# A change to a kernel

A Trainium2 kernel in Tile. Each change is traced through the code before it is run; then its result is given, and at the end why.

## The inputs

From the reference program:

~~~python
D_MODEL = 1024
BATCH = 1
SEQ = 256
DEPTH = 2
HEAD_DIM = 64
MIX_WIDTH = D_MODEL
DIFF_WIDTH = MIX_WIDTH // 2
DIFF_HEADS = DIFF_WIDTH // (2 * HEAD_DIM)
SWA_WIDTH = MIX_WIDTH - DIFF_WIDTH
SWA_Q_HEADS = SWA_WIDTH // HEAD_DIM
SWA_KV_HEADS = 2
SWA_GROUP = SWA_Q_HEADS // SWA_KV_HEADS
WINDOW = 128
BLOCK = 128
D_FF = ((8 * D_MODEL // 3 + 127) // 128) * 128
ROPE_THETA = 10000.0
ALPHA = (2.0 * DEPTH) ** 0.25
BETA = (8.0 * DEPTH) ** -0.25
LN_EPS = 1e-5
RMS_EPS = 1e-5
DQ = DIFF_HEADS * 2 * HEAD_DIM
DK = DIFF_HEADS * 2 * HEAD_DIM
DV = DIFF_HEADS * 2 * HEAD_DIM
SQ = SWA_Q_HEADS * HEAD_DIM
SK = SWA_KV_HEADS * HEAD_DIM
SV = SWA_KV_HEADS * HEAD_DIM
IN_COLS = DQ + DK + DV + SQ + SK + SV
kernel_name = "hymba_diffattn_swa_macaron_deepnorm_encoder"
_drawn_inputs = setup_inputs
def setup_inputs(seed: int = 0) -> dict:
    key = jax.random.key(seed)
    ks = jax.random.split(key, 14)
    f32 = jnp.float32
    x = jax.random.normal(ks[0], (BATCH, SEQ, D_MODEL), f32)
    positions = jnp.broadcast_to(jnp.arange(SEQ, dtype=jnp.int32)[None, :], (BATCH, SEQ))
    col_scale = jnp.concatenate([
        jnp.ones((DQ + DK,), f32), jnp.full((DV,), BETA, f32),
        jnp.ones((SQ + SK,), f32), jnp.full((SV,), BETA, f32)])
    w_in = jax.random.normal(ks[1], (DEPTH, D_MODEL, IN_COLS), f32) * (D_MODEL ** -0.5) * col_scale
    w_out = jax.random.normal(ks[2], (DEPTH, MIX_WIDTH, D_MODEL), f32) * (MIX_WIDTH ** -0.5) * BETA
    diff_lambda = jax.random.normal(ks[3], (DEPTH, 4, HEAD_DIM), f32) * 0.1
    diff_subln_g = 1.0 + 0.02 * jax.random.normal(ks[4], (DEPTH, 2 * HEAD_DIM), f32)
    swa_sink = 0.5 * jax.random.normal(ks[5], (DEPTH, SWA_Q_HEADS), f32)
    ffn1_w_in = jax.random.normal(ks[6], (DEPTH, D_MODEL, 2 * D_FF), f32) * (D_MODEL ** -0.5)
    ffn1_w_out = jax.random.normal(ks[7], (DEPTH, D_FF, D_MODEL), f32) * (D_FF ** -0.5) * BETA
    ffn2_w_in = jax.random.normal(ks[8], (DEPTH, D_MODEL, 2 * D_FF), f32) * (D_MODEL ** -0.5)
    ffn2_w_out = jax.random.normal(ks[9], (DEPTH, D_FF, D_MODEL), f32) * (D_FF ** -0.5) * BETA
    ln_g = 1.0 + 0.02 * jax.random.normal(ks[10], (DEPTH, 3, D_MODEL), f32)
    ln_b = 0.02 * jax.random.normal(ks[11], (DEPTH, 3, D_MODEL), f32)
    return {"x": x, "positions": positions, "w_in": w_in, "w_out": w_out,
            "diff_lambda": diff_lambda, "diff_subln_g": diff_subln_g, "swa_sink": swa_sink,
            "ffn1_w_in": ffn1_w_in, "ffn1_w_out": ffn1_w_out,
            "ffn2_w_in": ffn2_w_in, "ffn2_w_out": ffn2_w_out,
            "ln_g": ln_g, "ln_b": ln_b}
def setup_inputs(seed=0):
    import zlib
    import numpy as np
    out = dict(_drawn_inputs(seed))
    spreads = {}
    factors = {'diff_lambda': 5.643, 'diff_subln_g': 8.0, 'swa_sink': 8.0}
    for name, (base, spread) in spreads.items():
        noise = np.random.default_rng([zlib.crc32(name.encode()), seed]).standard_normal(out[name].shape)
        drawn = base * np.exp(spread * noise) if base else spread * noise
        out[name] = __import__('jax').numpy.asarray(drawn.astype(out[name].dtype))
    for name, factor in factors.items():
        out[name] = (out[name] * factor).astype(out[name].dtype)
    return out
~~~

## The kernel

This version passes the check below.

~~~python
import math
from contextlib import ExitStack
import concourse.bass as bass
import concourse.tile as tile
from concourse import mybir
from concourse.masks import make_identity
from concourse._compat import with_exitstack
F32 = mybir.dt.float32
F32R = mybir.dt.float32r
BF16 = mybir.dt.bfloat16
I32 = mybir.dt.int32
AF = mybir.ActivationFunctionType
ALU = mybir.AluOpType
AX = mybir.AxisListType
PSUM = bass.MemoryType.PSUM
PE = mybir.EngineType.PE
ACT = mybir.EngineType.Activation
DVE = mybir.EngineType.DVE
P = 128
SEQ = 256
D = 1024
KT = D // P
DFF = 2816
JT = DFF // P
DEPTH = 2
HD = 64
ALPHA = (2.0 * DEPTH) ** 0.25
LN_EPS = 1e-5
RMS_EPS = 1e-5
SCALE = HD ** -0.5
NEG = -(2.0 ** 100)
MAGIC = 1.5 * 2.0 ** 23
TAIL = 6
SPLIT = 3
TCUT = 2
LOOK = 8
NB = 4
LATER = 100
WARM = 9
STR = (1, 2, 3, 4, 5, 6, 7, 8)
MIX = 14
ORDER = """
P dq 0 2; P dk 0 1; P dq 0 1; P dk 0 2; X; P dq 0 1; P dk 0 1; P dk 1 1; P dq 1 1; P dk 1 1; P dq 1 1; P dk 1 1;
P dq 1 1; P dk 1 1; P dv 1 1; P sk 0 2; P dq 1 1; P sk 1 1; T dk 0; T dq 0; P sk 1 2; P sk 0 1; T dk 1; P sq 1
1; P sk 0 1; S d 0; S d 0; T dq 1; P sk 1 1; P dv 1 1; P sq 0 1; P dv 0 1; P dv 1 1; P sq 0 1; P dv 1 1; S d 1;
S d 1; T sk 0; P sq 0 2; A 0 0; T sk 1; P dv 0 3; A 0 1; T sq 0; V 0; S s 0; A 1 0; S s 0; A 1 1; G; P sq 1 2; Y
0; P sq 1 1; V 1; O 0 2; T sq 1; O 0 2; B 0 0; S s 1; B 0 1; Y 1; W 0 0; W 0 1; S s 1; O 1 1; O 0 1; O 1 1; O 0
3; B 1 0; B 1 1; W 1 0; W 1 1; O 1 2; Z; O 1 4
"""
class Weights:
    def __init__(self, tc, pool, tmp, srcs):
        self.tc, self.nc, self.pool, self.tmp, self.srcs = tc, tc.nc, pool, tmp, srcs
        self.made = []
    def _halves(self, i, raw, nm=""):
        nc = self.nc
        n = raw.shape[-1]
        tag, bufs = ("", LOOK + 1) if n == 1024 else ("f", 2)
        wh = self.pool.tile([P, n], F32R, tag="wh" + tag, name=f"wh{i}{nm}", bufs=bufs)
        wl = self.pool.tile([P, n], F32R, tag="wl" + tag, name=f"wl{i}{nm}", bufs=bufs)
        nc.scalar.copy(wh, raw)
        with self.tc.high_priority(-LATER):
            nc.vector.tensor_tensor(wl, raw, wh.bitcast(F32), ALU.subtract)
        return [tuple(w[:, c : c + 512] for w in (wh, wl)) for c in range(0, n, 512)]
    def _make_pair(self, i):
        dv = self.nc.vector
        kind = self.srcs[i][0]
        a, b = slice(0, 512), slice(512, 1024)
        if kind == "Sb":
            r0, r1, ta = (self.pool.tile([P, 1024], F32, tag="raw", name=f"raw{i}{c}", bufs=5) for c in "abt")
            for r, src in zip((r0, r1), self.srcs[i][1:]):
                self.nc.sync.dma_start(r, src)
            self.pair = r0, r1, ta
            with self.tc.high_priority(-LATER // 2):
                dv.tensor_tensor(ta[:, a], r0[:, b], r0[:, a], ALU.subtract)
                dv.tensor_tensor(ta[:, b], r0[:, b], r1[:, b], ALU.add)
            self.made.append(self._halves(i, r1, "b"))
        elif kind == "St":
            r0, r1, ta = self.pair
            t4 = self.tmp.tile([P, 512], F32, tag="tmp", name=f"t4_{i}")
            with self.tc.high_priority(-LATER // 2):
                dv.tensor_tensor(r0[:, b], r1[:, b], ta[:, a], ALU.add)
                dv.tensor_tensor(t4, r1[:, a], r0[:, b], ALU.subtract)
            self.pair = r0, t4
            self.made.append(self._halves(i, ta, "t"))
        else:
            r0, t4 = self.pair
            self.made.append(self._halves(i, r0, "a") + self._halves(i, t4, "f"))
    def _make(self, i):
        nc = self.nc
        if isinstance(self.srcs[i][0], str) and self.srcs[i][0] != "A":
            return self._make_pair(i)
        by_dma = isinstance(self.srcs[i], tuple) and self.srcs[i][0] == "A"
        raw = self.pool.tile([P, 1024], F32, tag="raw", name=f"raw{i}", bufs=5)
        wh = self.pool.tile([P, 1024], F32R, tag="wh", name=f"wh{i}", bufs=LOOK + 1)
        wl = self.pool.tile([P, 1024], F32R, tag="wl", name=f"wl{i}", bufs=LOOK + 1)
        n = 512 if i < 3 else 1024
        src = self.srcs[i]
        if by_dma:
            nc.sync.dma_start(raw, src[1])
            nc.scalar.copy(wh, raw)
            nc.scalar.mul(wl, wh.bitcast(F32), -1.0)
            nc.gpsimd.dma_start(wl, src[1], accum_op=ALU.add)
            self.made.append((wh, wl))
            return
        rows = src if isinstance(src, tuple) else (src,)
        for c in range(0, 1024, n):
            s = slice(c, c + n)
            for q, r in enumerate(rows):
                h = P // len(rows)
                (nc.sync if i or c else nc.scalar).dma_start(raw[q * h : (q + 1) * h, s], r[:, s])
            with self.tc.high_priority(0 if i < 3 else -LATER):
                nc.scalar.copy(wh[:, s], raw[:, s])
                nc.vector.tensor_tensor(wl[:, s], raw[:, s], wh[:, s].bitcast(F32), ALU.subtract)
        self.made.append((wh, wl))
    def upto(self, n):
        while len(self.made) < min(n, len(self.srcs)):
            self._make(len(self.made))
    def get(self, i):
        self.upto(i + LOOK + 1)
        return self.made[i]
@with_exitstack
def encoder_kernel(
    ctx: ExitStack,
    tc: tile.TileContext,
    x_tok: bass.AP,
    x_tr: bass.AP,
    pos: bass.AP,
    inv: bass.AP,
    f1_b: bass.AP,
    f1_in: bass.AP,
    f1_out: bass.AP,
    m_in: bass.AP,
    m_in2: bass.AP,
    m_out: bass.AP,
    f2_b: bass.AP,
    f2_in: bass.AP,
    f2_out: bass.AP,
    lam_v: bass.AP,
    sub_g: bass.AP,
    sink: bass.AP,
    ln_g: bass.AP,
    ln_b: bass.AP,
    out: bass.AP,
):
    nc = tc.nc
    ctx.enter_context(tc.manual_schedule(engines={PE}))
    cp = ctx.enter_context(tc.tile_pool(name="cp", bufs=1))
    wp = ctx.enter_context(tc.tile_pool(name="wp", bufs=1))
    gp = ctx.enter_context(tc.tile_pool(name="gp", bufs=11))
    xp = ctx.enter_context(tc.tile_pool(name="xp", bufs=5))
    tp = ctx.enter_context(tc.tile_pool(name="tp", bufs=9))
    sp = ctx.enter_context(tc.tile_pool(name="sp", bufs=4))
    ps = ctx.enter_context(tc.tile_pool(name="ps", bufs=8, space=PSUM))
    mm = nc.tensor.matmul
    dv = nc.vector
    tail = [k for k in range(JT) if k // 2 not in STR]
    assert len(tail) == TAIL and len(STR) == JT - MIX
    def ffn_rows(b, w_in, w_out):
        row = lambda k: w_out[k * P : (k + 1) * P, :]
        rows = [b[k] for k in range(KT)]
        for j in range(NB, JT):
            cols = [w_in[j - NB, s] for s in range(2)]
            if j < MIX:
                rows += cols
            else:
                q = STR[j - MIX]
                rows += [("Sb", row(2 * q), row(2 * q + 1)), ("St",), cols[0], ("Sa",), ("A", cols[1]) if (j - MIX) % 2 == 0 else cols[1]]
        return rows + [row(k) for k in tail]
    srcs = []
    for l in range(DEPTH):
        srcs += ffn_rows(f1_b[l], f1_in[l], f1_out[l])
        for c in range(3):
            srcs += [m_in[l, c, q] for q in range(4)]
        srcs += [m_in2[l, q] for q in range(2)]
        srcs += [m_in[l, 3, q] for q in range(4)]
        srcs += [m_out[l, k * P : (k + 1) * P, :] for k in range(KT // 2)]
        srcs += [tuple(m_out[l, 512 + 256 * v + HD * n : 512 + 256 * v + HD * (n + 1), :] for v in range(2))
                 for n in range(KT // 2)]
        srcs += ffn_rows(f2_b[l], f2_in[l], f2_out[l])
    W = Weights(tc, wp, tp, srcs)
    wi = 0
    xx = cp.tile([P, KT, 2, 2, P], F32R, name="xx")
    warm = cp.tile([P, 1], F32, name="warm")
    nc.gpsimd.memset(warm, 0.0)
    nc.scalar.activation(warm, warm, AF.Silu)
    one = nc.const_aps.tensor
    wps = ps.tile([P, 512], F32, tag="b", name="wps")
    for _ in range(WARM):
        mm(wps, one(1.0, [P, P], BF16), one(1.0, [P, 512], BF16), start=True, stop=True)
    def load_xt(k0, k1):
        k = slice(k0, k1)
        xr = tp.tile([P, 2, k1 - k0, P], F32, tag="tmp", name=f"xr{k0}")
        nc.sync.dma_start(xr, x_tr[:, :, k, :])
        xv = xr.rearrange("p t k c -> p k t c")
        dv.tensor_copy(xx[:, k, 0], xv)
        dv.tensor_tensor(xx[:, k, 1], xv, xx[:, k, 0].bitcast(F32), ALU.subtract)
    for k0, k1 in ((0, 1), (1, 2), (2, 4), (4, 6), (6, 8)):
        load_xt(k0, k1)
        W.upto(k1)
    x = []
    def load_x():
        for t in range(2):
            xt = xp.tile([P, D], F32, tag="x", name=f"x_in{t}")
            nc.sync.dma_start(xt, x_tok[t * P : (t + 1) * P, :])
            x.append(xt)
    ident = cp.tile([P, P], F32, name="ident")
    make_identity(nc, ident)
    mask = cp.tile([P, 3, P], F32, name="mask")
    nc.gpsimd.memset(mask, 0.0)
    nc.gpsimd.affine_select(out=mask[:, 2, :], in_=mask[:, 2, :], compare_op=ALU.is_ge, fill=NEG,
                            base=0, pattern=[[-1, P]], channel_multiplier=1)
    nc.gpsimd.affine_select(out=mask[:, 0, :], in_=mask[:, 0, :], compare_op=ALU.is_ge, fill=NEG,
                            base=0, pattern=[[1, P]], channel_multiplier=-1)
    mask = mask.rearrange("p a b -> p (a b)")
    mhalf = cp.tile([P, 4], F32, name="mhalf")
    nc.gpsimd.memset(mhalf, -0.5)
    pos_i = cp.tile([P, 2], I32, name="pos_i")
    inv_t = cp.tile([P, 32], F32, name="inv_t")
    cos_t = cp.tile([P, 2, 2, HD], F32, name="cos_t")
    sin_t = cp.tile([P, 2, 2, HD], F32, name="sin_t")
    def rotary():
        nc.sync.dma_start(pos_i, pos)
        nc.sync.dma_start(inv_t, inv.partition_broadcast(P))
        pos_f = cp.tile([P, 2], F32, name="pos_f")
        dv.tensor_copy(pos_f, pos_i)
        rt = tp.tile([P, 7, 2, 32], F32, tag="tmp", name="rt")
        a, d2, d1, d0, n, th, r = (rt[:, i] for i in range(7))
        for t in range(2):
            dv.tensor_scalar(a[:, t, :], inv_t, pos_f[:, t : t + 1], None, ALU.mult)
        def rnd(o, i, f):
            dv.tensor_scalar(o, i, f, MAGIC, ALU.mult, ALU.add)
            dv.tensor_scalar(o, o, MAGIC, None, ALU.subtract)
        def fma(o, i, f, b):
            dv.scalar_tensor_tensor(o, i, f, b, ALU.mult, ALU.add)
        two_pi = 2.0 * math.pi
        def parts(v, e):
            hi = round(v * 2.0 ** e) / 2.0 ** e
            return hi, v - hi
        ds = ((d2, 24), (d1, 17), (d0, 10))
        rho = {}
        for d, e in ds:
            rnd(d, a, 2.0 ** -e)
            fma(a, d, -(2.0 ** e), a)
            rho[e] = _centred(e)
        fma(th, d2, rho[24], a)
        fma(th, d1, rho[17], th)
        fma(th, d0, rho[10], th)
        rnd(n, th, 1.0 / two_pi)
        pa, pb = parts(two_pi, 13)
        fma(r, n, -pa, a)
        for d, e in ds:
            fma(r, d, parts(rho[e], 13)[0], r)
        fma(r, n, -pb, r)
        for d, e in ds:
            fma(r, d, parts(rho[e], 13)[1], r)
        lim = 3.1415925
        dv.tensor_scalar(r, r, lim, -lim, ALU.min, ALU.max)
        dv.tensor_scalar(a, r, -1.0, None, ALU.mult)
        dv.tensor_tensor(a, a, r, ALU.max)
        dv.tensor_scalar(a, a, -1.0, math.pi / 2, ALU.mult, ALU.add)
        nc.scalar.activation(sin_t[:, 1, :, 32:64], r, AF.Sin)
        nc.scalar.activation(cos_t[:, 1, :, 0:32], a, AF.Sin)
        dv.tensor_copy(cos_t[:, 1, :, 32:64], cos_t[:, 1, :, 0:32])
        dv.tensor_scalar(sin_t[:, 1, :, 0:32], sin_t[:, 1, :, 32:64], -1.0, None, ALU.mult)
        for tab in (cos_t, sin_t):
            dv.tensor_scalar(tab[:, 0], tab[:, 1], SCALE, None, ALU.mult)
    def load_gb(l, n):
        gt = gp.tile([P, D], F32, tag="g", name=f"lng{l}{n}")
        nc.sync.dma_start(gt, ln_g[l, n].partition_broadcast(P))
        bt = gp.tile([P, D], F32, tag="g", name=f"lnb{l}{n}")
        nc.sync.dma_start(bt, ln_b[l, n].partition_broadcast(P))
        return gt, bt
    def to_xt(src, t, nm, hs=(0, 1), gain=None):
        with tc.high_priority():
            for h in hs:
                tr = ps.tile([P, 4, P], F32, tag="b", name=f"tr_{nm}{t}{h}")
                for i in range(4):
                    c = (4 * h + i) * P
                    nc.tensor.transpose(tr[:, i, :], src[:, c : c + P], ident)
                dh = xx[:, 4 * h : 4 * h + 4, 0, t, :]
                dl = xx[:, 4 * h : 4 * h + 4, 1, t, :]
                if gain is None:
                    nc.scalar.copy(dh, tr)
                    dv.tensor_tensor(dl, tr, dh.bitcast(F32), ALU.subtract)
                else:
                    nc.scalar.mul(dh, tr, gain)
                    dv.scalar_tensor_tensor(dl, tr, gain, dh.bitcast(F32), ALU.mult, ALU.subtract)
    def layer_norm(acc, t, c, gb, nm, last=False):
        with tc.high_priority():
            z = xp.tile([P, D], F32, tag="x", name=f"x_{nm}{t}")
            st = sp.tile([P, len(acc), 6], F32, tag="st", name=f"st_{nm}{t}")
            for i, (s, a, *_) in enumerate(acc):
                dv.scalar_tensor_tensor(z[:, s], a, c / ALPHA, x[t][:, s], ALU.mult, ALU.add)
                dv.bn_stats(st[:, i, :], z[:, s])
            mv = sp.tile([P, 2], F32, tag="mv", name=f"mv_{nm}{t}")
            dv.bn_aggr(mv, st.rearrange("p a b -> p (a b)"))
            rs = sp.tile([P, 1], F32, tag="rs", name=f"rs_{nm}{t}")
            dv.tensor_scalar(rs, mv[:, 1:2], LN_EPS / (ALPHA * ALPHA), None, ALU.add)
            nc.gpsimd.tensor_tensor(rs, rs, mhalf[:, 0:1], ALU.pow)
            for h in range(2):
                s = slice(512 * h, 512 * h + 512)
                dv.scalar_tensor_tensor(z[:, s], z[:, s], mv[:, 0:1], gb[0][:, s], ALU.subtract, ALU.mult)
            for i, (a, b) in enumerate(((0, 512), (512, 768), (768, 1024)) if last and t else ((0, 512), (512, 1024))):
                s = slice(a, b)
                dv.scalar_tensor_tensor(z[:, s], z[:, s], rs, gb[1][:, s], ALU.mult, ALU.add)
                if last:
                    (nc.scalar if i == 2 else nc.sync).dma_start(out[t * P : (t + 1) * P, s], z[:, s])
        x[t] = z
    def ffn(l, n, last=False):
        nonlocal wi
        nm = f"{l}{n}"
        gs, gvs, sm = {}, {}, {}
        def g_tile(q):
            gs[q] = gp.tile([P, 2, 2, SEQ], F32R, tag="g", name=f"g_{nm}_{q}")
        def first(ts, mid=None):
            hp = [[ps.tile([P, 512], F32, tag="b", name=f"hb_{nm}_{t}{s}") for s in range(2)] for t in ts]
            for k in range(KT):
                wh, wl = W.get(wi + k)
                parts = ((0, wh, 0), (0, wl, 1), (1, wh, 2))
                if wi + k < 3:
                    todo = [(t, hb, parts[e], s) for s in range(2) for e in (0, 2, 1) for t, hb in zip(ts, hp)]
                elif wi == 0 and k < KT - 1:
                    todo = [(t, hb, parts[e], s) for e in (0, 2, 1) for t, hb in zip(ts, hp) for s in range(2)]
                else:
                    todo = [(t, hb, p, s) for t, hb in zip(ts, hp) for p in parts for s in range(2)]
                for t, hb, (g, ww, e), s in todo:
                    mm(hb[s], xx[:, k, g, t, :], ww[:, 512 * s : 512 * s + 512],
                       start=(k == 0 and e == 0), stop=(k == KT - 1 and e == 2))
                if k == KT - 3 and mid is not None:
                    mid()
            out = []
            for t, hb in zip(ts, hp):
                sg = tp.tile([P, 512], F32, tag="tmp", name=f"sgb_{nm}_{t}")
                nc.scalar.activation(sg, hb[0], AF.Silu)
                gv = tp.tile([P, 512], F32, tag="tmp", name=f"gvb_{nm}_{t}")
                dv.tensor_tensor(gv, sg, hb[1], ALU.mult)
                out.append(gv)
            return out
        def first_t(gv, t):
            tr = ps.tile([P, 4, P], F32, tag="b", name=f"trg_{nm}{t}")
            for i in range(4):
                nc.tensor.transpose(tr[:, i, :], gv[:, i * P : (i + 1) * P], ident)
            for q in range(2):
                if not t:
                    g_tile(q)
                a = slice(t * P, (t + 1) * P)
                dh = gs[q][:, :, 0, a]
                nc.scalar.copy(dh, tr[:, 2 * q : 2 * q + 2, :])
                dv.tensor_tensor(gs[q][:, :, 1, a], tr[:, 2 * q : 2 * q + 2, :], dh.bitcast(F32), ALU.subtract)
                if q in STR:
                    if not t:
                        gvs[q] = tp.tile([P, 2, 2, P], F32, tag="tmp", name=f"gvt_{nm}_{q}")
                    nc.scalar.copy(gvs[q][:, :, t, :], tr[:, 2 * q : 2 * q + 2, :])
                    if t:
                        sums_of(q, *(gvs[q][:, i, u, :] for i in range(2) for u in range(2)))()
        def wide(h, w, flip=False):
            for k in range(KT):
                mm(h, w[0][:, k * P : (k + 1) * P], xx[:, k], start=(k == 0 and not flip),
                   stop=(k == KT - 1 and flip), skip_group_check=flip)
        def narrow(h, w, flip=False):
            for k in range(KT):
                mm(h[:, 1, :], w[1][:, k * P : (k + 1) * P], xx[:, k, 0], start=(k == 0 and flip),
                   stop=(k == KT - 1 and not flip), skip_group_check=flip)
        def gather(h, tl, s):
            nc.scalar.copy(tl[:, s], h[:, 1, :])
            dv.tensor_tensor(tl[:, s], h[:, 0, :], tl[:, s], ALU.add)
        def gated(j, tl):
            nc.scalar.activation(tl[:, 0], tl[:, 0], AF.Silu)
            gv = gvs[j] = tl[:, 1]
            dv.tensor_tensor(gv, tl[:, 0], gv, ALU.mult)
            parts_of(j, gv)()
        def parts_of(j, gv):
            q, jj = divmod(j, 2)
            if not jj:
                g_tile(q)
            n = P if q in STR and jj == 0 else SEQ
            nc.scalar.copy(gs[q][:, jj, 0, 0:n], gv[:, 0:n])
            dv.tensor_tensor(gs[q][:, jj, 1, 0:n], gv[:, 0:n], gs[q][:, jj, 0, 0:n].bitcast(F32), ALU.subtract)
            if q in STR and jj:
                return sums(q, gvs[j - 1], gv)
            return lambda: None
        def bank(j, s):
            return ps.tile([P, 2, SEQ], F32, tag="b", name=f"h{'gu'[s]}_{nm}_{j}")
        def tl_tile(j):
            return tp.tile([P, 2, SEQ], F32, tag="tmp", name=f"tl_{nm}_{j}")
        def half(j, s, tl, w):
            h = bank(j, s)
            wide(h, w)
            narrow(h, w)
            hc = tp.tile([P, 2, SEQ], F32, tag="tmp", name=f"hc_{nm}_{j}{s}")
            nc.scalar.copy(hc, h)
            dv.tensor_tensor(tl[:, s], hc[:, 0], hc[:, 1], ALU.add)
        def col(*js, flip=False):
            nonlocal wi
            ts = []
            for j in js:
                hs = [bank(j, s) for s in range(2)]
                tl = tl_tile(j)
                ws = [W.get(wi), W.get(wi + 1)]
                wi += 2
                ts.append((j, hs, tl, ws))
            one, two = (narrow, wide) if flip else (wide, narrow)
            for j, hs, tl, ws in ts:
                for s in range(2):
                    one(hs[s], ws[s], flip)
            for j, hs, tl, ws in ts:
                for s in range(2):
                    two(hs[s], ws[s], flip)
                    gather(hs[s], tl, s)
                gated(j, tl)
        def sums(q, g0, g1):
            return sums_of(q, g0[:, 0:P], g0[:, P:SEQ], g1[:, 0:P], g1[:, P:SEQ])
        def sums_of(q, a11, a21, a12, a22):
            f = tp.tile([P, 4, P], F32, tag="tmp", name=f"sf_{nm}_{q}")
            pool, tag = (xp, "x") if STR.index(q) < 3 else (gp, "g")
            s = pool.tile([P, 2, 4, P], F32R, tag=tag, name=f"s_{nm}_{q}")
            sh, sl = s[:, 0], s[:, 1]
            dv.tensor_tensor(f[:, 0], a21, a22, ALU.subtract)
            dv.tensor_tensor(f[:, 1], a11, f[:, 0], ALU.subtract)
            dv.tensor_tensor(f[:, 2], a21, a11, ALU.subtract)
            dv.tensor_tensor(f[:, 3], a12, f[:, 1], ALU.subtract)
            sm[q] = sh, sl
            def split():
                nc.scalar.copy(sh, f)
                dv.tensor_tensor(sl, f, sh.bitcast(F32), ALU.subtract)
            return split
        first_x = l == 0 and n == 0
        if first_x:
            g0, g1 = first((0, 1))
        else:
            (g0,) = first((0,), lambda: to_xt(x[1], 1, f"x{nm}"))
            (g1,) = first((1,))
        wi += KT
        if not first_x:
            first_t(g0, 0)
        col(NB)
        if first_x:
            first_t(g0, 0)
        first_t(g1, 1)
        def loads(j):
            nonlocal gb
            if first_x and j == NB + 2:
                load_x()
                rotary()
            if j == JT - 2:
                gb = load_gb(l, n)
                if n == 0:
                    load_mix(l)
        gb = None
        for j in (NB + 1, *range(NB + 2, MIX, 2)):
            col(*((j,) if j == NB + 1 else (j, j + 1)), flip=(j % 4 == 0 or j == NB + 1))
            loads(j)
        pp = {}
        def pair(i, ops):
            q = STR[i]
            sh, sl = sm[q]
            what = {2: (1, 0), 3: 3, 5: 0, 7: 2, 1: (0, 0), 6: 1, 4: (1, 1)}
            for c, (bh, bl) in ops:
                if c not in pp:
                    pp[c] = ps.tile([P, 512], F32, tag="b", name=f"pp_{nm}_{c}")
                v = what[c]
                if isinstance(v, tuple):
                    ah, al = (gs[q][:, v[0], e, v[1] * P : (v[1] + 1) * P] for e in range(2))
                else:
                    ah, al = sh[:, v], sl[:, v]
                for e, (g, ww) in enumerate(((ah, bh), (ah, bl), (al, bh))):
                    mm(pp[c], g, ww, start=(i == 0 and e == 0), stop=(c in (1, 5, 6, 7) and i == len(STR) - 1 and e == 2))
        with tc.manual_schedule(engines={ACT, DVE}):
            split = lambda: None
            W.get(wi)
            for i, j in enumerate(range(MIX, JT)):
                tl = tl_tile(j)
                w = W.made[wi : wi + 5]
                (b21, b22), (t1, t3), wg, (b11, t2, t4), wu = w
                pair(i, ((2, b21), (3, b22), (5, t1), (7, t3)))
                W.get(wi + 1)
                half(j, 0, tl, wg)
                W.get(wi + 2)
                if i:
                    split = parts_of(j - 1, gvs[j - 1])
                W.get(wi + 3)
                pair(i, ((1, b11), (6, t2), (4, t4)))
                half(j, 1, tl, wu)
                nc.scalar.activation(tl[:, 0], tl[:, 0], AF.Silu)
                gv = gvs[j] = tl[:, 1]
                dv.tensor_tensor(gv, tl[:, 0], gv, ALU.mult)
                split()
                split = lambda: None
                W.get(wi + 5)
                loads(j)
                wi += 5
            parts_of(JT - 1, gv)()
        kl = tail[-SPLIT]
        lo, hi = slice(0, 512), slice(512, 1024)
        c22 = ps.tile([P, 512], F32, tag="b", name=f"acc_{nm}_11")
        acc = [[(lo, pp[2], None, tail[-1]), (hi, pp[3], None, tail[-1])],
               [(lo, pp[4], None, tail[-1]), (hi, c22, tail[0], tail[-SPLIT - 1] if last else tail[-1])]]
        fin = acc[1]
        def step(k, w, t, todo):
            wh, wl = w
            q, kk = divmod(k, 2)
            gh = gs[q][:, kk, 0, t * P : (t + 1) * P]
            gl = gs[q][:, kk, 1, t * P : (t + 1) * P]
            for g, ww, e in ((gh, wh, 0), (gh, wl, 1), (gl, wh, 2)):
                for s, a, ka, kb in todo:
                    mm(a, g, ww[:, s], start=(k == ka and e == 0), stop=(k == kb and e == 2))
        v = tp.tile([P, 512], F32, tag="tmp", name=f"v_{nm}")
        c = 0.5 / ALPHA
        add = lambda xs, p: dv.scalar_tensor_tensor(xs, p, c, xs, ALU.mult, ALU.add)
        nc.scalar.copy(v, pp[1])
        add(x[0][:, lo], pp[1])
        dv.tensor_tensor(v, pp[6], v, ALU.add)
        u5 = tp.tile([P, 512], F32, tag="tmp", name=f"u_{nm}")
        dv.tensor_tensor(u5, pp[5], v, ALU.add)
        add(x[0][:, hi], u5)
        dv.tensor_tensor(v, pp[7], v, ALU.add)
        add(x[1][:, lo], v)
        dv.tensor_tensor(v, pp[5], v, ALU.add)
        add(x[1][:, hi], v)
        ws = []
        for k in tail:
            ws.append(W.get(wi))
            wi += 1
            step(k, ws[-1], 0, acc[0])
        layer_norm(acc[0], 0, 0.5, gb, nm, last)
        if last:
            fin = [acc[1][0]] + [(slice(o, o + 256), ps.tile([P, 256], F32, tag="b", name=f"acc_{nm}_1{o}"),
                                  kl, tail[-1]) for o in (512, 768)]
        todo = [(i, acc[1]) for i in range(TAIL - SPLIT)]
        todo += [(i, [c]) for c in fin for i in range(TAIL - SPLIT, TAIL)]
        for n_, (i, cs) in enumerate(todo):
            if n_ == len(todo) - TCUT and not last:
                to_xt(x[0], 0, f"y{nm}")
            step(tail[i], ws[i], 1, cs)
            if last and cs is acc[1] and i == TAIL - SPLIT - 1:
                s, a = acc[1][1][:2]
                dv.scalar_tensor_tensor(x[1][:, s], a, 0.5 / ALPHA, x[1][:, s], ALU.mult, ALU.add)
        layer_norm(fin, 1, 0.5, gb, nm, last)
    mixc = {}
    def load_mix(l):
        lv = sp.tile([P, 4, HD], F32, tag="lv", name=f"lv{l}", bufs=1)
        nc.sync.dma_start(lv, lam_v[l].partition_broadcast(P))
        gsb = sp.tile([P, 1], F32, tag="gsb", name=f"gsb{l}", bufs=1)
        nc.sync.dma_start(gsb, sub_g[l].rearrange("(p o) -> p o", o=1))
        snk = sp.tile([P, 8], F32, tag="snk", name=f"snk{l}", bufs=1)
        nc.sync.dma_start(snk, sink[l].partition_broadcast(P))
        mixc[l] = (lv, gsb, snk)
    def mixer(l):
        nonlocal wi
        lam_init = 0.8 - 0.6 * math.exp(-0.3 * l)
        lv, gsb, snk = mixc[l]
        lp = sp.tile([P, 2, HD], F32, tag="lp", name=f"lp{l}", bufs=1)
        lvv = lv.rearrange("p (a b) d -> p a b d", a=2)
        dv.tensor_tensor(lp, lvv[:, :, 0, :], lvv[:, :, 1, :], ALU.mult)
        ls = sp.tile([P, 2], F32, tag="ls", name=f"ls{l}", bufs=1)
        dv.tensor_reduce(ls, lp, AX.X, ALU.add)
        le = sp.tile([P, 2], F32, tag="le", name=f"le{l}", bufs=1)
        nlam = sp.tile([P, 1], F32, tag="nlam", name=f"nlam{l}", bufs=1)
        dv.tensor_scalar(gsb, gsb, 1.0 - lam_init, None, ALU.mult)
        qT = [gp.tile([P, 4, SEQ], F32R, tag="g", name=f"dqT{l}{i}") for i in range(2)]
        kT = [gp.tile([P, 4, SEQ], F32R, tag="g", name=f"dkT{l}{i}") for i in range(2)]
        sqT = [gp.tile([P, 4, SEQ], F32R, tag="g", name=f"sqT{l}{i}") for i in range(2)]
        sk2 = gp.tile([P, 2, SEQ], F32R, tag="g", name=f"skT{l}")
        skT = [sk2[:, i : i + 1, :] for i in range(2)]
        vs = sp.tile([P, 2, P], F32, tag="vs", name=f"vs{l}", bufs=1)
        vd = gp.tile([P, 2, 4 * P], F32, tag="g", name=f"vd{l}")
        def proj(w0, npc, t, nm):
            cols = 512 if npc == 4 else 256
            per = 1024 // cols
            pt = ps.tile([P, 512], F32, tag="b", name=f"pj_{l}_{nm}{t}")
            def part(k0):
                for k in (k0, k0 + 1):
                    wh, wl = W.get(w0 + k // per)
                    s = slice((k % per) * cols, (k % per) * cols + cols)
                    o = pt[:, 0:cols]
                    mm(o, xx[:, k, 0, t, :], wh[:, s], start=(k == 0), stop=False)
                    mm(o, xx[:, k, 0, t, :], wl[:, s], start=False, stop=False)
                    mm(o, xx[:, k, 1, t, :], wh[:, s], start=False, stop=(k == KT - 1))
            return pt, [lambda k=k: part(k) for k in range(0, KT, 2)]
        def rope_(pt, nh, t, nm, perm=False):
            w = nh * HD
            src = pt[:, 0:w].rearrange("p (h d) -> p h d", d=HD)
            m1 = tp.tile([P, 512], F32, tag="tmp", name=f"m1_{l}_{nm}{t}")
            m2 = tp.tile([P, 512], F32, tag="tmp", name=f"m2_{l}_{nm}{t}")
            r = tp.tile([P, 512], F32, tag="tmp", name=f"r_{l}_{nm}{t}")
            m1v = m1[:, 0:w].rearrange("p (h d) -> p h d", d=HD)
            m2v = m2[:, 0:w].rearrange("p (h d) -> p h d", d=HD)
            tab = int(nm[-1] == "k")
            c = cos_t[:, tab, t : t + 1, :].to_broadcast([P, nh, HD])
            dv.tensor_tensor(m1v, src, c, ALU.mult)
            sn = sin_t[:, tab, t : t + 1, :].to_broadcast([P, nh, HD]).rearrange("p h (x d) -> p h x d", x=2)
            dv.tensor_tensor(m2v.rearrange("p h (x d) -> p h x d", x=2),
                             src.rearrange("p h (x d) -> p h x d", x=2)[:, :, ::-1, :], sn, ALU.mult)
            if perm:
                pv = "p (kv i d) -> p kv i d"
                ro = r[:, 0:w].rearrange("p (i kv d) -> p kv i d", kv=2, d=HD)
                dv.tensor_tensor(ro, m1[:, 0:w].rearrange(pv, kv=2, d=HD), m2[:, 0:w].rearrange(pv, kv=2, d=HD), ALU.add)
            else:
                dv.tensor_tensor(r[:, 0:w], m1[:, 0:w], m2[:, 0:w], ALU.add)
            return r
        def rope(*a):
            with tc.high_priority():
                return rope_(*a)
        def transp(r, n, dst, t, nm):
            tr = ps.tile([P, 4, P], F32, tag="b", name=f"tq_{l}_{nm}{t}")
            for i in range(n):
                nc.tensor.transpose(tr[:, i, :], r[:, i * P : (i + 1) * P], ident)
            a = slice(t * P, (t + 1) * P)
            nc.scalar.copy(dst[0][:, :, a], tr[:, 0:n, :])
            dv.tensor_tensor(dst[1][:, :, a], tr[:, 0:n, :], dst[0][:, :, a].bitcast(F32), ALU.subtract)
        def qk(os, q, k, h, kh, qt):
            b = slice(qt * P, (qt + 1) * P)
            for i, (m, n) in enumerate(((0, 0), (0, 1), (1, 0))):
                for c, o in enumerate(os):
                    a = slice(64 * c, 64 * c + 64)
                    mm(o, q[m][a, h, b], k[n][a, kh, :], start=(i == 0), stop=(i == 2))
        def diff_scores(qt, u):
            nm = f"{l}{qt}{u}"
            with tc.high_priority():
                sc = [ps.tile([P, 2, SEQ], F32, tag="b", name=f"sd{nm}{c}") for c in range(2)]
                for i in range(2):
                    qk([s[:, i, :] for s in sc], qT, kT, 2 * u + i, 2 * u + i, qt)
                mx = sp.tile([P, 4], F32, tag="mx", name=f"mxd{nm}")
                for c in range(2):
                    dv.tensor_reduce(mx[:, 2 * c : 2 * c + 2], sc[c], AX.X, ALU.max, negate=True)
                e = gp.tile([P, 2, 2, SEQ], F32, tag="g", name=f"ed{nm}")
                den = sp.tile([P, 4], F32, tag="den", name=f"dd{nm}", bufs=8)
                for c in range(2):
                    for i in range(2):
                        q = 2 * c + i
                        nc.scalar.activation(e[:, c, i, :], sc[c][:, i, :], AF.Exp, bias=mx[:, q : q + 1],
                                             accum_out=den[:, q : q + 1])
                rc = sp.tile([P, 2], F32, tag="rc", name=f"rd{nm}", bufs=8)
                dv.reciprocal(rc, den[:, 2:4])
                wt = sp.tile([P, 2], F32, tag="wt", name=f"wt{nm}")
                dv.scalar_tensor_tensor(wt, den[:, 0:2], nlam, rc, ALU.mult, ALU.mult)
                ep = sp.tile([P, 2], F32, tag="ep", name=f"ep{nm}", bufs=8)
                dv.scalar_tensor_tensor(ep, den[:, 0:2], RMS_EPS, den[:, 0:2], ALU.mult, ALU.mult)
                for i in range(2):
                    dv.scalar_tensor_tensor(e[:, 0, i, :], e[:, 1, i, :], wt[:, i : i + 1], e[:, 0, i, :], ALU.mult, ALU.add)
            return e, ep
        def swa_scores(qt, u):
            nm = f"{l}{qt}{u}"
            with tc.high_priority():
                sc = [ps.tile([P, 2, SEQ], F32, tag="b", name=f"ss{nm}{v}") for v in range(2)]
                for i in range(2):
                    qk([s[:, i, :] for s in sc], sqT, skT, 2 * u + i, 0, qt)
                mx = sp.tile([P, 4], F32, tag="mx", name=f"mxs{nm}")
                sk = snk.rearrange("p (v u i) -> p u v i", v=2, u=2)[:, u]
                for i in range(2):
                    for v in range(2):
                        q = 2 * v + i
                        dv.tensor_tensor_reduce(sc[v][:, i, :], sc[v][:, i, :], mask[:, (1 - qt) * P : (3 - qt) * P], 1.0, sk[:, v, i : i + 1],
                                                ALU.add, ALU.max, mx[:, q : q + 1])
                mx2 = mx.rearrange("p (v i) -> p v i", v=2)
                es = sp.tile([P, 4], F32, tag="es", name=f"es{nm}")
                es2 = es.rearrange("p (v i) -> p v i", v=2)
                dv.tensor_tensor(es2, sk, mx2, ALU.subtract)
                dv.tensor_scalar(mx, mx, -1.0, None, ALU.mult)
                nc.scalar.activation(es, es, AF.Exp)
                e = gp.tile([P, 2, 2, SEQ], F32, tag="g", name=f"esw{nm}")
                den = sp.tile([P, 4], F32, tag="den", name=f"ds{nm}", bufs=8)
                for i in range(2):
                    for v in range(2):
                        q = 2 * v + i
                        nc.scalar.activation(e[:, v, i, :], sc[v][:, i, :], AF.Exp, bias=mx[:, q : q + 1],
                                             accum_out=den[:, q : q + 1])
                rc = sp.tile([P, 4], F32, tag="rc", name=f"rs{nm}", bufs=8)
                dv.tensor_tensor(rc, den, es, ALU.add)
                dv.reciprocal(rc, rc)
                for i in range(2):
                    for v in range(2):
                        q = 2 * v + i
                        dv.tensor_scalar(e[:, v, i, :], e[:, v, i, :], rc[:, q : q + 1], None, ALU.mult)
            return e
        def trans_p(e0, e1, nm):
            tr = ps.tile([P, 2, 2, P], F32, tag="b", name=f"tp{nm}")
            for i, ee in enumerate((e0, e1)):
                for k in range(2):
                    nc.tensor.transpose(tr[:, i, k, :], ee[:, k * P : (k + 1) * P], ident)
            pT = tp.tile([P, 2, 2, P], F32, tag="tmp", name=f"pT{nm}")
            nc.scalar.copy(pT, tr)
            return pT
        def diff_pv(qt, units, pTs, y):
            with tc.high_priority():
                o = ps.tile([P, 4, P], F32, tag="b", name=f"od{l}{qt}")
                sq = sp.tile([P, 4], F32, tag="sq", name=f"sq{l}{qt}")
                f = sp.tile([P, 4], F32, tag="f", name=f"f{l}{qt}")
                for u in range(2):
                    for i in range(2):
                        hd = 2 * u + i
                        for k in range(2):
                            mm(o[:, hd, :], pTs[u][:, i, k, :], vd[:, k, hd * P : (hd + 1) * P], start=(k == 0), stop=(k == 1))
                for hd in range(4):
                    jk = tp.tile([P, P], F32, tag="jk", name=f"jk{l}{qt}{hd}", bufs=1)
                    nc.scalar.activation(jk, o[:, hd, :], AF.Square, accum_out=sq[:, hd : hd + 1])
                for u in range(2):
                    w = slice(2 * u, 2 * u + 2)
                    dv.scalar_tensor_tensor(f[:, w], sq[:, w], 1.0 / (2 * HD), units[u][1], ALU.mult, ALU.add)
                nc.gpsimd.tensor_tensor(f, f, mhalf, ALU.pow)
                for hd in range(4):
                    nc.scalar.mul(y[:, hd * P : (hd + 1) * P], o[:, hd, :], f[:, hd : hd + 1])
        def swa_pv(qt, units):
            o = ps.tile([P, 4, P], F32, tag="b", name=f"os{l}{qt}")
            pTs = {}
            def tr_(u):
                for v in range(2):
                    e = units[u]
                    pTs[u, v] = trans_p(e[:, v, 0, :], e[:, v, 1, :], f"s{l}{qt}{u}{v}")
            def mm_(u):
                for k in range(2):
                    for v in range(2):
                        a = slice(v * HD, (v + 1) * HD)
                        mm(o[a, 2 * u : 2 * u + 2, :], vs[:, k, a], pTs[u, v][:, :, k, :], start=(k == 0), stop=(k == 1))
            def part(op, n):
                with tc.high_priority():
                    if op == "B":
                        tr_(n)
                    else:
                        mm_(n)
                    if op == "W" and n == 1:
                        dh = xx[:, 4:8, 0, qt, :]
                        nc.scalar.copy(dh, o)
                        dv.tensor_tensor(xx[:, 4:8, 1, qt, :], o, dh.bitcast(F32), ALU.subtract)
            return part
        wq, wk, wv, wsk, wsq, wo = wi, wi + 4, wi + 8, wi + 12, wi + 14, wi + 18
        wi += 26
        nc.scalar.activation(le, ls, AF.Exp)
        dv.tensor_tensor(nlam, le[:, 1:2], le[:, 0:1], ALU.subtract)
        dv.tensor_scalar(nlam, nlam, lam_init, None, ALU.subtract)
        y = [xp.tile([P, D], F32, tag="x", name=f"y{l}{t}") for t in range(2)]
        w0 = {"dq": wq, "dk": wk, "dv": wv, "sk": wsk, "sq": wsq}
        dst = {"dq": (qT, 4), "dk": (kT, 4), "sk": (skT, 1), "sq": (sqT, 4)}
        pj, r, units, pTs, sw, acc, done = {}, {}, {}, {}, {}, {}, {}
        def do_p(nm, t, c):
            if (nm, t) not in pj:
                pj[nm, t] = proj(w0[nm], 2 if nm == "sk" else 4, t, nm)
            pt, parts = pj[nm, t]
            for _ in range(c):
                parts.pop(0)()
            if parts:
                return
            if nm == "dv":
                nc.scalar.copy(vd[:, t, :], pt)
            else:
                r[nm, t] = rope(pt, 2 if nm == "sk" else 8, t, nm, nm == "sq")
            if nm == "sk":
                nc.scalar.copy(vs[:, t, :], pt[:, P : 2 * P])
        def do_s(k, q):
            u = units.setdefault((k, q), [])
            u.append((diff_scores if k == "d" else swa_scores)(q, len(u)))
        def do_a(q, u):
            e, _ = units["d", q][u]
            with tc.high_priority():
                pTs.setdefault(q, {})[u] = (trans_p(e[:, 0, 0, :], e[:, 0, 1, :], f"d{l}{q}{u}"))
        def do_w(op, q, n):
            if q not in sw:
                sw[q] = swa_pv(q, units["s", q])
            sw[q](op, n)
        def do_o(t, c):
            if t not in acc:
                acc[t] = [ps.tile([P, 512], F32, tag="b", name=f"ao{l}{t}{h}") for h in range(2)]
            for k in range(done.get(t, 0), done.get(t, 0) + c):
                wh, wl = W.get(wo + k)
                for g, ww, e in ((0, wh, 0), (0, wl, 1), (1, wh, 2)):
                    for h in range(2):
                        s = slice(512 * h, 512 * h + 512)
                        mm(acc[t][h], xx[:, k, g, t, :], ww[:, s], start=(k == 0 and e == 0), stop=(k == KT - 1 and e == 2))
            done[t] = done.get(t, 0) + c
            if done[t] == KT:
                layer_norm([(slice(512 * h, 512 * h + 512), acc[t][h]) for h in range(2)], t, 1.0, gbs[0], f"{l}1")
        gbs = []
        heads = ("dq", "dk", "dv", "sk", "sq")
        log = []
        for tok in ORDER.split(";"):
            op, *ar = tok.split()
            ar = [int(v) if v.isdigit() else v for v in ar]
            full = lambda nm, t: sum(v[3] for v in log if v[:3] == ("P", nm, t)) == 4
            num = lambda *v: log.count(v)
            rows = lambda t: sum(v[2] for v in log if v[:2] == ("O", t))
            if op == "P":
                ok = ar[1] == 0 or num("X")
            elif op == "T":
                ok = full(*ar)
            elif op == "S":
                a = ar[0] if ar[0] == "d" else "s"
                ok = num("T", a + "k", 0) and num("T", a + "k", 1) and num("T", a + "q", ar[1])
            elif op == "A":
                ok = num("S", "d", ar[0]) > ar[1]
            elif op == "V":
                ok = num("A", ar[0], 0) and num("A", ar[0], 1) and full("dv", 0) and full("dv", 1)
            elif op == "B":
                ok = num("S", "s", ar[0]) > ar[1]
            elif op == "W":
                ok = num("B", ar[0], ar[1]) and (ar[1] == 0 or num("W", ar[0], 0) and all(full(nm, ar[0]) for nm in heads)) and full("sk", 0) and full("sk", 1)
            elif op == "Y":
                ok = all(full(nm, ar[0]) for nm in heads) and num("V", ar[0])
            elif op == "O":
                ok = num("Y", ar[0]) and num("G") and (rows(ar[0]) + ar[1] <= 4 or num("W", ar[0], 1))
            elif op == "Z":
                ok = rows(0) == KT
            else:
                ok = True
            if not ok:
                raise ValueError(f"out of order: {tok}")
            log.append((op, *ar))
            if op == "P":
                do_p(*ar)
            elif op == "T":
                nm, t = ar
                transp(r[nm, t], dst[nm][1], dst[nm][0], t, nm)
            elif op == "X":
                to_xt(x[1], 1, f"m{l}")
            elif op == "Z":
                to_xt(x[0], 0, f"z{l}")
            elif op == "S":
                do_s(*ar)
            elif op == "A":
                do_a(*ar)
            elif op == "V":
                diff_pv(ar[0], units["d", ar[0]], pTs[ar[0]], y[ar[0]])
            elif op in ("B", "W"):
                do_w(op, *ar)
            elif op == "Y":
                to_xt(y[ar[0]], ar[0], f"y{l}", (0,), gsb)
            elif op == "O":
                do_o(*ar)
            elif op == "G":
                gbs.append(load_gb(l, 1))
    for l in range(DEPTH):
        ffn(l, 0)
        mixer(l)
        ffn(l, 2, last=(l == DEPTH - 1))
def _centred(e):
    from decimal import Decimal, getcontext
    getcontext().prec = 60
    tp = 2 * Decimal("3.14159265358979323846264338327950288419716939937510582097494459")
    r = Decimal(2 ** e) % tp
    if r > tp / 2:
        r -= tp
    return float(r)
def kernel(**inputs):
    import numpy as _np
    import concourse.bacc as _bacc
    import concourse.tile as _tile
    from concourse import mybir as _mybir
    from concourse.bass_utils import run_bass_kernel_spmd as _run
    def a(n):
        return _np.asarray(inputs[n])
    x = a("x").reshape(SEQ, D)
    def ffn_in(w):
        w = w.reshape(DEPTH, KT, P, 2, JT, P)
        first = w[:, :, :, :, :NB].reshape(DEPTH, KT, P, 2 * NB * P)
        rest = w[:, :, :, :, NB:].transpose(0, 4, 3, 2, 1, 5).reshape(DEPTH, JT - NB, 2, P, KT * P)
        return first, rest
    f1_b, f1_in = ffn_in(a("ffn1_w_in"))
    f2_b, f2_in = ffn_in(a("ffn2_w_in"))
    w_in = a("w_in")
    m_in = w_in[:, :, :2048].reshape(DEPTH, 4, 2, P, 4, 512).transpose(0, 4, 1, 3, 2, 5).reshape(DEPTH, 4, 4, P, 1024)
    m_in2 = w_in[:, :, 2048:].reshape(DEPTH, 2, 4, P, 256).transpose(0, 1, 3, 2, 4).reshape(DEPTH, 2, P, 1024)
    inv = _np.power(_np.float32(10000.0), -_np.arange(0, HD, 2, dtype=_np.float32) / _np.float32(HD)).astype(_np.float32)
    ins = [
        ("x_tok", x),
        ("x_tr", x.reshape(2, P, KT, P).transpose(3, 0, 2, 1)),
        ("pos", a("positions").reshape(2, P).T),
        ("inv", inv),
        ("f1_b", f1_b),
        ("f1_in", f1_in),
        ("f1_out", a("ffn1_w_out")),
        ("m_in", m_in),
        ("m_in2", m_in2),
        ("m_out", a("w_out")),
        ("f2_b", f2_b),
        ("f2_in", f2_in),
        ("f2_out", a("ffn2_w_out")),
        ("lam_v", a("diff_lambda")),
        ("sub_g", a("diff_subln_g")),
        ("sink", a("swa_sink")),
        ("ln_g", a("ln_g")),
        ("ln_b", a("ln_b")),
    ]
    nc = _bacc.Bacc("TRN2", target_bir_lowering=False, num_devices=1)
    arrays, args = {}, []
    for name, v in ins:
        v = _np.ascontiguousarray(v)
        arrays[f"in_{name}_dram"] = v
        args.append(nc.dram_tensor(f"in_{name}_dram", v.shape, _mybir.dt.from_np(v.dtype), kind="ExternalInput").ap())
    args.append(nc.dram_tensor("out_0_dram", (SEQ, D), F32, kind="ExternalOutput").ap())
    with _tile.TileContext(nc) as tc:
        encoder_kernel(tc, *args)
    r = _run(nc, [arrays], core_ids=[0])
    return r.results[0]["out_0_dram"].reshape(1, SEQ, D)
~~~

## The check

Each version is built for the chip and then run in the instruction-level simulator with its race detector on. The run must end, and the outputs must be finite and agree with the reference within bounds. A version can fail by a data race, a semaphore race, a deadlock, NaN or inf, wrong values, a read of memory that it has not written, or a refusal by the build. The simulator fills memory that was never written with NaN and refuses most reads of bytes that still belong to an earlier tile. Tile gives a tile its slot at its first write; tiles of one tag take their slots in the order in which the code first writes them, while other ready work may be reordered; a deadlock over slots is found when the kernel is built. The race detector takes semaphore waits and drains, with what follows from them, as order. Queue order serves between TensorE's matmuls and transposes, except in the row-tile case below; on another engine it does not order a compute instruction's write after an earlier compute instruction's read, whatever the distance. It also counts as data races, when nothing orders them, two engines on one PSUM bank and 32-partition quadrant, reads included; two matmuls from different row tiles of one tiling mode into one bank and quadrant; and two Pool instructions in which different Q7 cores both read or both write the same 16 partitions, the cores being counted from each operand's start partition. A wait on an engine's compute instruction covers its earlier compute instructions. Most reads of SBUF or PSUM bytes last written under another tensor's name are refused, padding included.

## Change 1, to the kernel above

~~~diff
--- before.py
+++ after.py
@@ -465,7 +465,9 @@
                     ah, al = sh[:, v], sl[:, v]
                 for e, (g, ww) in enumerate(((ah, bh), (ah, bl), (al, bh))):
                     mm(pp[c], g, ww, start=(i == 0 and e == 0), stop=(c in (1, 5, 6, 7) and i == len(STR) - 1 and e == 2))
-        with tc.manual_schedule(engines={ACT, DVE}):
+        order = tc.manual_schedule(engines={ACT, DVE})
+        order.__enter__()
+        if True:
             split = lambda: None
             W.get(wi)
             for i, j in enumerate(range(MIX, JT)):
@@ -517,11 +519,9 @@
         add(x[1][:, lo], v)
         dv.tensor_tensor(v, pp[5], v, ALU.add)
         add(x[1][:, hi], v)
-        ws = []
-        for k in tail:
-            ws.append(W.get(wi))
-            wi += 1
-            step(k, ws[-1], 0, acc[0])
+        ws = W.made[wi : wi + TAIL]
+        for k, w in zip(tail, ws):
+            step(k, w, 0, acc[0])
         layer_norm(acc[0], 0, 0.5, gb, nm, last)
         if last:
             fin = [acc[1][0]] + [(slice(o, o + 256), ps.tile([P, 256], F32, tag="b", name=f"acc_{nm}_1{o}"),
@@ -532,10 +532,14 @@
             if n_ == len(todo) - TCUT and not last:
                 to_xt(x[0], 0, f"y{nm}")
             step(tail[i], ws[i], 1, cs)
+            if not last and n_ != len(todo) - TCUT - 1:
+                W.get(wi + n_ + 1)
             if last and cs is acc[1] and i == TAIL - SPLIT - 1:
                 s, a = acc[1][1][:2]
                 dv.scalar_tensor_tensor(x[1][:, s], a, 0.5 / ALPHA, x[1][:, s], ALU.mult, ALU.add)
+        wi += TAIL
         layer_norm(fin, 1, 0.5, gb, nm, last)
+        order.__exit__(None, None, None)
     mixc = {}
     def load_mix(l):
         lv = sp.tile([P, 4, HD], F32, tag="lv", name=f"lv{l}", bufs=1)
~~~

### Trace

1. The hunks in order.
 - Hunk 1 turns `with tc.manual_schedule(engines={ACT, DVE}):` into `order.__enter__()`, with the loop body under `if True:`.
 - Hunk 2 replaces the tail's `W.get(wi)` calls with the slice `W.made[wi : wi + TAIL]`. It no longer advances `wi` there and makes no weights during the t=0 steps.
 - Hunk 3 adds `W.get(wi + n_ + 1)` inside the t=1 steps, skipping `n_ == len(todo) - TCUT - 1`, and only when `not last`. Tags touched: `raw` (5), `wh` and `wl` (9 each).
 - Hunk 4 adds `wi += TAIL` after the loop and `order.__exit__` after `layer_norm(fin, 1, ...)`. The fixed ACT and DVE order now spans the adds, both layer norms, `to_xt` of x[0] and the added weight splits.

2. Does the slice in hunk 2 hold six entries? The last trip of the `MIX..JT` loop runs `W.get(wi + 5)`, then `wi += 5`. `get` calls `upto(i + LOOK + 1)`, so with the new wi the list holds indices up to wi+8. Tail entries wi..wi+5 exist, and each is a plain row producing `(wh, wl)` of 1024 columns. Nothing is unmade, so no index error or unwritten read comes from here.

3. Which slots are held at that point? Each source item takes one 1024-wide `wh` and one `wl`: a plain row and an "A" item do, and "Sb", "St" and "Sa" each make one through `_halves` (the 512-wide extra uses tags `whf`/`wlf`). `bufs=LOOK + 1` is 9. Items wi..wi+8 therefore fill all nine slots of each tag. Here item wi+9 needs wi's release, wi+10 needs wi+1's, and so on up to wi+14, which needs wi+5's.

4. Is the t=0 half at risk under the fixed order? Its steps use wi..wi+5, already split. The DVE adds read pp[1], pp[5], pp[6] and pp[7], whose last matmuls (`stop` at i = 7) are earlier on PE. `layer_norm(acc[0], 0, ...)` follows on DVE, fed by PE steps that do not wait for new weights. The Pool `pow` in the middle waits only for DVE's `rs`. This half progresses.

5. The t=1 loop for a call that is not last, first trips. TAIL 6, SPLIT 3 and two entries in `fin` give 3 + 2*3 = 9 entries, n_ = 0..8. `W.get(wi + n_ + 1)` makes everything up to index wi+n_+9.
 - n_=0: tail[0] with both halves, its last use; makes wi+9 into the slot of wi. Free after this step.
 - n_=1 and 2: wi+10 and wi+11, into slots of wi+1 and wi+2. Also free after their steps.

6. Middle trips. n_=3 steps tail[3] on lo only, then makes wi+12, which needs wi+3; that is read again at n_=6. n_=4 makes wi+13 (needs wi+4, read at 7), n_=5 makes wi+14 (needs wi+5, read at 8). Could these block PE before n_=8? ACT and DVE stall in order at those copies. PE runs step 6, then at n_=7 the transposes of `to_xt(x[0], ...)`. They need x[0], from layer norm 0, earlier on DVE than the stall, and two PSUM tiles. Of eight slots, at most pp[4] and c22 stay live with pp[2] and pp[3] already drained by the norm, so two are free. Steps 7 and 8 then run without any ACT or DVE result from behind the stall, and free wi+4 and wi+5. This part resolves.

7. Trip n_=6 is skipped: len 9 - 2 - 1 = 6. Trip n_=7 calls `W.get(wi + 8)`, which makes up to index wi+16, so both wi+15 and wi+16 appear. Trip n_=8 calls `W.get(wi + 9)` and makes wi+17. The skip therefore delays an item but does not reduce the total. The replaced code ended with `W.get(wi + 5)`, reaching only wi+14, the item whose slot comes from wi+5.

8. Whose slot does wi+15 need? After the tail is finished the nine slots hold wi+6..wi+14. Those are not tail rows but the next phase's weights. After ffn(l, 0) they are m_in items: wq = wi+6..wi+9, wk = wi+10..wi+13, wv starts at wi+14. When can any be released? `proj` is run for both t: `P dq 1`, `P dk 1` and `P dv 1` each read the same items with `xx[:, k, g, 1, :]`, so a release waits for those t=1 reads.

9. What do the t=1 reads depend on? ORDER has `X` before any `P .. 1`, and X is `to_xt(x[1], 1, ...)`: PE transposes x[1], the `z` written by `layer_norm(fin, 1, ...)`. The matmuls that follow read the resulting xx.

10. Where is that layer norm on DVE? After the loop, still before `order.__exit__`. For wi+15 `_make` emits `nc.vector.tensor_tensor(wl[:, s], raw[:, s], ...)` at n_=7, earlier in code. With DVE under `manual_schedule`, its instructions stay in code order, so the `-LATER` priority cannot move the split behind the norm. The closed chain is: `wl` of wi+15 waits for a slot among wi+6..wi+14; that slot waits for `P dq 1` or another t=1 projection; that waits for x[1]; x[1] waits for the norm, which is behind `wl` of wi+15 on DVE. The ACT copy of `wh` for wi+15 is equally stuck. No other slot in the tag becomes free.

11. Does ffn(0, 2) escape? Its successor is ffn(1, 0), whose `first((0,), mid)` and `first((1,))` both read `W.get(wi + k)` for k 0..7, that is wi+6..wi+13 of the old count; wi+14 is the next column weight, read over both t. The second pass again needs x[1]. Same cycle. The last ffn is exempt through `not last`, but ffn(0, 0) is already reached.

12. Remaining places. The copies use F32R and F32 SBUF operands on ACT and DVE as before, and no new operand type, PSUM bank sharing or tile name appears. `wi += TAIL` leaves the index where the removed increments left it.

13. Weighing: the cycle is fixed by code order and the count of nine slots, so it holds on every schedule and arises in the first ffn. Slot cycles are detected while the kernel is built, before any run could show values or races. The forecast is a deadlock over the `wh`/`wl` slots at item wi+15.

Verdict before the run: it deadlocks (chance of passing: 4 in 100).

### Result

The version deadlocked.

~~~text
DeadlockException: Deadlock detected!
Tile gsb1_6592 (needed by I-6593, InstDMACopy from kernel.py::548) is waiting for a slot of tag 'gsb' of pool 'sp' (bufs=1); all of that tag's slots are held by gsb0_1791.
Tile snk1_6594 (needed by I-6595, InstDMACopy from kernel.py::550) is waiting for a slot of tag 'snk' of pool 'sp' (bufs=1); all of that tag's slots are held by snk0_1793.
Tile nlam1_6883 (needed by I-6895, InstTensorTensor from kernel.py::733) is waiting for a slot of tag 'nlam' of pool 'sp' (bufs=1); all of that tag's slots are held by nlam0_2082.
Tile wh83_2041 (needed by I-2044, InstTensorCopy from kernel.py::112) is waiting for a slot of tag 'wh' of pool 'wp' (bufs=9); all of that tag's slots are held by wh74_1844, wh75_1881, wh76_1887, wh77_1964, wh78_1976, wh79_1988, wh80_1997, wh81_2006, wh82_2015.
Tile raw88_2142 (needed by I-2145, InstDMACopy from kernel.py::110) is waiting for a slot of tag 'raw' of pool 'wp' (bufs=5); all of that tag's slots are held by raw83_2040, raw84_2046, raw85_2055, raw86_2112, raw87_2130.
If the tiles on a line above must be live at the same time, raise bufs= for their tag or give some of them another tag.
  line 893, in kernel: with _tile.TileContext(nc) as tc:
~~~

## Trying a fix

Step 10 found it. With wi = 68 in ffn(0, 0), wh83 is wi+15 and the holders wh74 to wh82 are wi+6 to wi+14. The repair must stop the tail's prefetch at wi+14, the last item served by a tail slot.

~~~diff
--- before.py
+++ after.py
@@ -533,5 +533,5 @@
                 to_xt(x[0], 0, f"y{nm}")
             step(tail[i], ws[i], 1, cs)
-            if not last and n_ != len(todo) - TCUT - 1:
+            if not last and n_ < TAIL:
                 W.get(wi + n_ + 1)
             if last and cs is acc[1] and i == TAIL - SPLIT - 1:
~~~

Trips 0 to 5 now make wi+9 to wi+14, whose slots come from wi to wi+5. ACT and DVE can stall there until steps 6 to 8, but PE needs only x[0], already earlier on DVE, and two of six free PSUM slots. Item wi+15 comes after order.__exit__. The remaining risk is another wait in the wider fixed order that the first cycle hid, in the mixer's start or the last call. Chance of passing: 87 in 100.

The patched version passed the check.

The run confirms that a cap at wi+14 breaks the cycle and that the wider fixed order holds no other; the patched version was not run on a chip. It cures the fault but gives up making wi+15 to wi+17 inside the tail. "The repair must stop the tail's prefetch at wi+14" is too strong: only calls ahead of `layer_norm(fin, 1, ...)` in the order need that bound, and later items could also be made after `order.__exit__`.

## Why change 1 failed

The rule comes from `manual_schedule`, `bufs=LOOK + 1` and the message: in a fixed engine order, an instruction that waits for a slot holds back every later one of the same `manual_schedule` block on that engine, including one that the release of the slot depends on. In the kernel before the change the block ended before the tail, so DVE was free to run the norm ahead of a waiting split, and the tail calls reached only wi+13.

On a chip. The build stops while the instructions are being ordered, so no program exists and nothing reaches a chip.

The trace in hindsight. Steps 8 to 10 decided it, with the trips counted in step 7. Step 7 is false in "reaching only wi+14": the replaced `W.get(wi + 5)` makes up to wi+5+8 = wi+13, whose slot comes from wi+4. Step 6 is too low in "so two are free": its own pp[4] and c22 leave six of the eight PSUM slots. Step 1 also counts four hunks where the printed diff has three: its hunks 3 and 4 are one. None of these touches the finding. The patched version passes while it makes items up to wi+14 in trips 0 to 5, which bears out step 6 that the earlier trips do not block. Step 11, the same cycle in ffn(0, 2), was never shown by itself, since the build stopped on the first one and the patch removes both.

To carry over. When a fixed engine order is widened over code that prefetches into rotating slots, count the last index made before each instruction in that order, and check that the slot it needs is not freed only by work downstream of a later instruction on the same engine.
